# A change to a kernel

A Trainium2 kernel in Tile. Each change is traced through the code before it is run; then its result is given, and at the end why.

## The reference

~~~python
import jax, jax.numpy as jnp
from jax import lax
import numpy as np
D_MODEL = 1024
BATCH = 1
SEQ = 1024
DEPTH = 1
SB_HEADS = 8
SB_HEAD_DIM = 64
SB_WIDTH = SB_HEADS * SB_HEAD_DIM
Q_BLOCK = 128
CONV_GROUPS = 8
CONV_GROUP_DIM = 64
CONV_WIDTH = CONV_GROUPS * CONV_GROUP_DIM
CONV_KSIZE = 3
N_BRANCHES = 2
N_GROUPS = 4
EXPERTS_PER_GROUP = 8
N_EXPERTS = N_GROUPS * EXPERTS_PER_GROUP
TOP_K_IN_GROUP = 2
D_EXPERT = 256
NORM_EPS = 1e-6
IN_SIZES = (SB_WIDTH, SB_WIDTH, SB_WIDTH, CONV_WIDTH, CONV_WIDTH, CONV_WIDTH, D_MODEL, D_MODEL)
IN_PROJ_WIDTH = sum(IN_SIZES)
IN_SPLITS = tuple(int(s) for s in np.cumsum(IN_SIZES)[:-1])
kernel_name = "hybrid_stickbreak_shortconv_hmoe"
def rms_norm(x, g):
    xf = x.astype(jnp.float32)
    y = xf * lax.rsqrt(jnp.mean(xf * xf, axis=-1, keepdims=True) + NORM_EPS)
    return (y * g.astype(jnp.float32)).astype(x.dtype)
def stick_breaking_attention(q, k, v):
    B, H, S, dh = q.shape
    n_blocks = S // Q_BLOCK
    scale = SB_HEAD_DIM ** -0.5
    kf = k.astype(jnp.float32)
    vf = v.astype(jnp.float32)
    key_pos = jnp.arange(S)
    def one_block(i):
        start = i * Q_BLOCK
        qb = lax.dynamic_slice_in_dim(q, start, Q_BLOCK, axis=2).astype(jnp.float32)
        z = jnp.einsum('bhqd,bhkd->bhqk', qb, kf) * scale
        q_pos = start + jnp.arange(Q_BLOCK)
        mask = key_pos[None, :] < q_pos[:, None]
        neg_log_1m_beta = jnp.where(mask, jax.nn.softplus(z), 0.0)
        tail = lax.cumsum(neg_log_1m_beta, axis=3, reverse=True) - neg_log_1m_beta
        a = jnp.where(mask, jnp.exp(jax.nn.log_sigmoid(z) - tail), 0.0)
        return jnp.einsum('bhqk,bhkd->bhqd', a, vf)
    out = lax.map(one_block, jnp.arange(n_blocks))
    out = jnp.transpose(out, (1, 0, 3, 2, 4)).reshape(B, S, H * dh)
    return out.astype(q.dtype)
def short_conv_mixer(b_gate, c_gate, u, conv_w):
    S = u.shape[1]
    cu = c_gate * u
    cu_pad = jnp.pad(cu, ((0, 0), (CONV_KSIZE - 1, 0), (0, 0)))
    y = conv_w[0] * cu_pad[:, 0:S]
    for j in range(1, CONV_KSIZE):
        y = y + conv_w[j] * cu_pad[:, j:j + S]
    return b_gate * y
def hierarchical_moe(h, w_rg, b_rg, w_re, b_re, w_gate, w_up, w_down):
    N = h.shape[0]
    hf = h.astype(jnp.float32)
    g_logits = hf @ w_rg.astype(jnp.float32) + b_rg.astype(jnp.float32)
    g_prob = jax.nn.softmax(g_logits, axis=-1)
    _, g_idx = lax.top_k(g_logits, 1)
    g_w = jnp.take_along_axis(g_prob, g_idx, axis=-1)
    e_logits = (hf @ w_re.astype(jnp.float32) + b_re.astype(jnp.float32)).reshape(N, N_GROUPS, EXPERTS_PER_GROUP)
    e_in_group = jnp.take_along_axis(e_logits, g_idx[:, :, None], axis=1)[:, 0]
    top_v, top_i = lax.top_k(e_in_group, TOP_K_IN_GROUP)
    top_w = jax.nn.softmax(top_v, axis=-1)
    within = jnp.sum(jax.nn.one_hot(top_i, EXPERTS_PER_GROUP, dtype=jnp.float32) * top_w[..., None], axis=1)
    combine = (jax.nn.one_hot(g_idx[:, 0], N_GROUPS, dtype=jnp.float32)[:, :, None]
               * within[:, None, :] * g_w[:, :, None]).astype(h.dtype)
    y = jnp.zeros_like(h)
    for g in range(N_GROUPS):
        sl = slice(g * EXPERTS_PER_GROUP, (g + 1) * EXPERTS_PER_GROUP)
        act = jax.nn.silu(jnp.einsum('nd,edf->nef', h, w_gate[sl])) * jnp.einsum('nd,edf->nef', h, w_up[sl])
        act = act * combine[:, g, :, None]
        y = y + jnp.einsum('nef,efd->nd', act, w_down[sl])
    return y
def setup_inputs(seed: int = 0) -> dict:
    key = jax.random.key(seed)
    ks = jax.random.split(key, 20)
    f32 = jnp.float32
    nrm = lambda k, shape, fan_in: jax.random.normal(k, shape, f32) * (fan_in ** -0.5)
    gain = lambda k, shape: 1.0 + 0.05 * jax.random.normal(k, shape, f32)
    return {
        "x": jax.random.normal(ks[0], (BATCH, SEQ, D_MODEL), f32),
        "norm_mix_g": gain(ks[1], (DEPTH, D_MODEL)),
        "w_in": nrm(ks[2], (DEPTH, D_MODEL, IN_PROJ_WIDTH), D_MODEL),
        "q_norm_g": gain(ks[3], (DEPTH, SB_HEAD_DIM)),
        "k_norm_g": gain(ks[4], (DEPTH, SB_HEAD_DIM)),
        "conv_w": nrm(ks[5], (DEPTH, CONV_KSIZE, CONV_WIDTH), CONV_KSIZE),
        "w_sb_branch": nrm(ks[6], (DEPTH, SB_WIDTH, D_MODEL), SB_WIDTH),
        "w_conv_branch": nrm(ks[7], (DEPTH, CONV_WIDTH, D_MODEL), CONV_WIDTH),
        "w_out": nrm(ks[8], (DEPTH, D_MODEL, D_MODEL), D_MODEL),
        "norm_ffn_g": gain(ks[9], (DEPTH, D_MODEL)),
        "w_router_group": nrm(ks[10], (DEPTH, D_MODEL, N_GROUPS), D_MODEL),
        "b_router_group": 0.01 * jax.random.normal(ks[11], (DEPTH, N_GROUPS), f32),
        "w_router_expert": nrm(ks[12], (DEPTH, D_MODEL, N_EXPERTS), D_MODEL),
        "b_router_expert": 0.01 * jax.random.normal(ks[13], (DEPTH, N_EXPERTS), f32),
        "w_gate_e": nrm(ks[14], (DEPTH, N_EXPERTS, D_MODEL, D_EXPERT), D_MODEL),
        "w_up_e": nrm(ks[15], (DEPTH, N_EXPERTS, D_MODEL, D_EXPERT), D_MODEL),
        "w_down_e": nrm(ks[16], (DEPTH, N_EXPERTS, D_EXPERT, D_MODEL), D_EXPERT),
    }
def reference(x, norm_mix_g, w_in, q_norm_g, k_norm_g, conv_w, w_sb_branch, w_conv_branch,
              w_out, norm_ffn_g, w_router_group, b_router_group, w_router_expert,
              b_router_expert, w_gate_e, w_up_e, w_down_e):
    B, S, D = x.shape
    for l in range(DEPTH):
        h = rms_norm(x, norm_mix_g[l])
        proj = h @ w_in[l]
        q, k, v, c_b, c_c, c_u, g_a, g_b = jnp.split(proj, IN_SPLITS, axis=-1)
        q = rms_norm(q.reshape(B, S, SB_HEADS, SB_HEAD_DIM), q_norm_g[l]).transpose(0, 2, 1, 3)
        k = rms_norm(k.reshape(B, S, SB_HEADS, SB_HEAD_DIM), k_norm_g[l]).transpose(0, 2, 1, 3)
        v = v.reshape(B, S, SB_HEADS, SB_HEAD_DIM).transpose(0, 2, 1, 3)
        branch_a = stick_breaking_attention(q, k, v) @ w_sb_branch[l]
        branch_b = short_conv_mixer(c_b, c_c, c_u, conv_w[l]) @ w_conv_branch[l]
        merged = jax.nn.sigmoid(g_a) * branch_a + jax.nn.sigmoid(g_b) * branch_b
        x = x + merged @ w_out[l]
        h2 = rms_norm(x, norm_ffn_g[l]).reshape(B * S, D)
        y = hierarchical_moe(h2, w_router_group[l], b_router_group[l], w_router_expert[l],
                             b_router_expert[l], w_gate_e[l], w_up_e[l], w_down_e[l])
        x = x + y.reshape(B, S, D)
    return x
_drawn_inputs = setup_inputs
def setup_inputs(seed=0):
    import zlib
    import numpy as np
    out = dict(_drawn_inputs(seed))
    spreads = {}
    factors = {'q_norm_g': 2.741, 'k_norm_g': 3.267, 'b_router_group': 4.12, 'b_router_expert': 3.675}
    for name, (base, spread) in spreads.items():
        noise = np.random.default_rng([zlib.crc32(name.encode()), seed]).standard_normal(out[name].shape)
        drawn = base * np.exp(spread * noise) if base else spread * noise
        out[name] = __import__('jax').numpy.asarray(drawn.astype(out[name].dtype))
    for name, factor in factors.items():
        out[name] = (out[name] * factor).astype(out[name].dtype)
    return out
~~~

## The kernel

This version passes the check below. Parts that the changes do not touch are left out, as marked.

~~~python
from contextlib import ExitStack
import concourse.bass as bass
import concourse.tile as tile
from concourse import mybir
from concourse._compat import with_exitstack
import concourse._compat as _compat
def _warn_once_fixed(msg, *args, **kwargs):
    pass
_compat.warn_once_per_call_stack = _warn_once_fixed
_compat.log.warn_once_per_call_stack = _warn_once_fixed
try:
    bass.log.warn_once_per_call_stack = _warn_once_fixed
except Exception:
    pass
F32 = mybir.dt.float32
F32R = mybir.dt.float32r
BF16 = mybir.dt.bfloat16
I32 = mybir.dt.int32
AF = mybir.ActivationFunctionType
OP = mybir.AluOpType
AX = mybir.AxisListType
D = 1024
N = 1024
NH = 8
DH = 64
NE = 32
DE = 256
EPS = 1e-6
SLOTS = 96
NEG = -1.0e30
# ... lines 31 to 37 left out
):
    nc = tc.nc
    V, S, G, T, Y = nc.vector, nc.scalar, nc.gpsimd, nc.tensor, nc.sync
    ctx.enter_context(tc.manual_schedule())
    def pool(name, side="left", bufs=1, space=None):
        kw = dict(space=space) if space is not None else dict(reuse_waits="tile")
        return tc.alloc_tile_pool(name=name, bufs=bufs, side=side, **kw)
    consts = pool("consts")
    psum = pool("psum", space=bass.MemoryType.PSUM)
    dram = pool("dram", space=bass.MemoryType.DRAM)
    PS = psum.tile([128, 8, 512], F32, name="PS")
    h2d = dram.tile([N, D], F32, name="h2d")
    x2 = x.rearrange("b n d -> (b n) d")
    win = w_in[0]
    def mm(o, a, b, start, stop):
        T.matmul(o, a, b, start=start, stop=stop)
    def mm3(o, aH, aL, bH, bL, start, stop):
        mm(o, aH, bH, start, False)
        mm(o, aH, bL, False, False)
        mm(o, aL, bH, False, stop)
    def bcast_row(ap, n):
        return bass.AP(tensor=ap.tensor, offset=ap.offset, ap=[[0, 128], [1, n]])
    wp = pool("wp")
    WH = wp.tile([128, 3072], F32R, name="WH")
    WL = wp.tile([128, 3072], F32R, name="WL")
# ... lines 63 to 66 left out
    VT0 = vtp.tile([128, 8, 2, 128], F32R, name="vt0")
    hTp = pool("hT")
    hH = hTp.tile([128, 8, N], F32R, name="hH")
    hL = hTp.tile([128, 8, N], F32R, name="hL")
    xp = pool("xp", side="right")
    XT = [xp.tile([128, D], F32, name=f"x{t}") for t in range(8)]
    XN = [xp.tile([128, D], F32, name=f"xn{t}") for t in range(2)]
    xsq = xp.tile([128, D], F32, name="xsq")
    rows = consts.tile([28, 128], F32, name="rows")
    gq = consts.tile([128, 2, DH], F32, name="gq")
    Y.dma_start(XT[0], x2[0:128, :])
    Y.dma_start(rows[0:8], norm_mix_g[0].rearrange("(k p) -> k p", p=128))
    Y.dma_start(rows[8:20], conv_w[0].rearrange("j (b c) -> (j b) c", c=128))
    Y.dma_start(rows[20:28], norm_ffn_g[0].rearrange("(k p) -> k p", p=128))
    jp = xp.tile([128, 256], F32, name="jp")
    G.iota(jp, pattern=[[1, 256]], base=0, channel_multiplier=-1, allow_small_or_imprecise_dtypes=True)
    identF = consts.tile([128, 128], F32, name="identF")
    V.tensor_scalar(identF, jp[:, 0:128], 0.0, None, op0=OP.is_equal)
    cols = consts.tile([128, 28], F32, name="cols")
    T.transpose(PS[:, 7, 0:28], rows, identF[0:28, 0:28])
    V.tensor_copy(cols, PS[:, 7, 0:28])
    g1 = cols[:, 0:8]
    identR = consts.tile([128, 128], F32R, name="identR")
    identB = consts.tile([128, 128], BF16, name="identB")
    maskB = consts.tile([128, 256], BF16, name="maskB")
    beforeB = consts.tile([128, 128], BF16, name="beforeB")
    onesB = consts.tile([128, 128], BF16, name="onesB")
    gqk = consts.tile([128, DH], F32, name="gqk")
    def more_consts():
        V.tensor_copy(identR, identF)
        V.tensor_copy(identB, identF)
        V.tensor_scalar(maskB, jp, 0.0, NEG, op0=OP.is_ge, op1=OP.mult)
        V.tensor_scalar(beforeB, jp[:, 0:128], 0.0, None, op0=OP.is_gt)
        V.memset(onesB, 1.0)
        V.scalar_tensor_tensor(gqk, gq[:, 0], DH ** -0.5, gq[:, 1], op0=OP.mult, op1=OP.mult)
    def cw(j, b):
        return cols[:, 8 + 4 * j + b:9 + 4 * j + b]
    nrA = consts.tile([128, 16], F32, name="nrA")
    nrM = consts.tile([128, 16], F32, name="nrM")
    def rsqrt(y, ss, n, count, V=V):
        m, a = nrM[:, :n], nrA[:, :n]
        V.tensor_scalar(m, ss, 1.0 / count, EPS, op0=OP.mult, op1=OP.add)
        V.tensor_scalar(y.bitcast(I32), m.bitcast(I32), -0.5, float(0x5F3759DF), op0=OP.mult, op1=OP.add)
        for _ in range(3):
            V.tensor_mul(a, y, y)
            if V is G:
                V.tensor_mul(a, a, m)
                V.tensor_scalar(a, a, -0.5, 1.5, op0=OP.mult, op1=OP.add)
                V.tensor_mul(y, a, y)
            else:
                V.scalar_tensor_tensor(a, a, -0.5, m, op0=OP.mult, op1=OP.mult)
                V.scalar_tensor_tensor(y, a, 1.5, y, op0=OP.add, op1=OP.mult)
    WR = {}
    def w3_load(idx, kk, v=None):
        base, i = (0, idx) if idx < 4 else (1536, idx - 4)
        v = brp.tile([128, 1024], F32, name="br")[:, 0:768] if v is None else v
        v = v.rearrange("p (k j c) -> p k j c", k=2, j=3)
        for a in range(2):
            k = 2 * kk + a
            src = win[k * 128:(k + 1) * 128, base:base + 1536].rearrange("p (j c) -> p j c", j=3)
            Y.dma_start(v[:, a], src[:, :, i * 128:(i + 1) * 128])
        WR[idx, kk] = v
    def w3_split(idx, k):
        r = WR[idx, k // 2][:, k % 2]
        S.activation(WH3[:, k], r, AF.Copy, scale=g1[:, k:k + 1])
        V.scalar_tensor_tensor(WL3[:, k], r, g1[:, k:k + 1], WH3[:, k], op0=OP.mult, op1=OP.subtract)
        if idx and k in (1, 3):
            w3_load(idx, k // 2 + 2)
    xss = xp.tile([128, 8], F32, name="xss")
    xrs = xp.tile([128, 8], F32, name="xrs")
    def norm1s(t):
        S.activation(xsq, XT[t], AF.Square, accum_out=xss[:, t:t + 1])
        rsqrt(xrs[:, t:t + 1], xss[:, t:t + 1], 1, D, V if t == 0 else G)
    def norm1x(t):
        V.tensor_scalar(XN[t % 2], XT[t], xrs[:, t:t + 1], None, op0=OP.mult)
    def norm1b(t, n=1):
        xn = XN[t % 2]
        pb = PS[:, 2 * (t % 2):2 * (t % 2) + 2, :].rearrange("p b (k c) -> p (b k) c", c=128)
        tsl = slice(t * 128, (t + 1) * 128)
        for i in range(n):
            ks = slice(8 // n * i, 8 // n * (i + 1))
            for k in range(8 // n * i, 8 // n * (i + 1)):
                T.transpose(pb[:, k], xn[:, k * 128:(k + 1) * 128], identF)
            S.activation(hH[:, ks, tsl], pb[:, ks], AF.Copy)
            V.tensor_sub(hL[:, ks, tsl], pb[:, ks], hH[:, ks, tsl])
    FN1, FN2 = 4, 2
    LAG = 2
    PREP = [(0, 4, 6), (2, 8, 10), (8, 13, 16), (16, 20, 23), (24, 28, 31), (31, 36, 39), (41, 46, 49), (56, 61, 63)]
    ep = pool("ep")
    raw = ep.tile([128, 8, 256], F32, name="raw")
    qsq = ep.tile([128, 2, 256], F32, name="qsq")
    qss = ep.tile([128, 8, 4], F32, name="qss")
    qrs = ep.tile([128, 8, 4], F32, name="qrs")
    SETS = [ep.tile([128, 3, N], F32R, name=f"set{i}") for i in range(2)]
    VT = [VT0, ep.tile([128, 8, 2, 128], F32R, name="vt1")]
    ST = [ep.tile([128, 2, 384], F32R, name=f"st{i}") for i in range(2)]
    class Fill:
        def __init__(self):
            self.q, self.post, self.debt, self.slot = [], [], 0.0, 0
        def run(self, cost):
            self.debt += cost
            self.slot += 1
            while self.debt > 0:
                held = set()
                for i, (fn, c, blocked, kind) in enumerate(self.q):
                    if kind not in held:
                        if not blocked():
                            break
                        held.add(kind)
                    if len(held) == 2:
                        i = len(self.q)
                        break
                else:
                    i = len(self.q)
                if i == len(self.q):
                    self.debt = 0.0
                    return
                del self.q[i]
                fn()
                self.debt -= c
        def flush(self):
            todo, self.post = self.post, []
            for f in todo:
                f()
        def until(self, cond):
            while not cond():
                self.flush()
                if not cond():
                    self.run(max(0.01, 0.01 - self.debt))
    fill = Fill()
    busy = {}
    staged, wready = {}, {}
    prepped, scored, done = set(), set(), set()
    def early(since, lag):
        return since is None or fill.slot < since + lag
    def never():
        return False
    def w3_next(p, k):
        w3_split(p, k)
        wready[p, k] = fill.slot
    def qkv_mm(p, t, k, b):
        o = PS[:, b, 0:384]
        tsl = slice(t * 128, (t + 1) * 128)
        mm3(o, hH[:, k, tsl], hL[:, k, tsl], WH[:, k * 384:(k + 1) * 384],
            WL[:, k * 384:(k + 1) * 384], k == 0, k == 7)
        if t == 6 and k < 2:
            w3_load(p + 1, k)
        if t == 7:
            fill.post.append(lambda: w3_next(p + 1, k))
        if k == 7:
            busy[b] = None
            fill.post.append(lambda: qkv_out(p, t, b))
    def qkv_out(p, t, b):
        vt = VT[p % 2]
        done.add((p, t))
        o = PS[:, b, 0:384]
        busy[b] = fill.slot
        if p:
            assert (2 * p - 2, t // 2) in staged and (2 * p - 1, t // 2) in staged
        S.activation(raw[:, t], o[:, 0:256], AF.Copy)
        S.activation(qsq[:, t % 2], o[:, 0:256], AF.Square)
        pv = o[:, 256:384].rearrange("p (h d) -> p h d", h=2)
        vf = vt[:, t].rearrange("p h d -> p (h d)")
        vh = bass.AP(tensor=vf.tensor, offset=vf.offset, ap=[vf.ap[0], [192, 2], [1, 64]])
        vl = bass.AP(tensor=vf.tensor, offset=vf.offset + 64, ap=[vf.ap[0], [64, 2], [1, 64]])
        S.activation(vh, pv, AF.Copy)
        V.tensor_sub(vl, pv, vh)
        V.tensor_reduce(qss[:, t], qsq[:, t % 2].rearrange("p (g d) -> p g d", d=64), axis=AX.X, op=OP.add)
        if t % 2 == 1:
            h2_ = slice(t - 1, t + 1)
            rs = qrs[:, h2_].rearrange("p t g -> p (t g)")
            rsqrt(rs, qss[:, h2_].rearrange("p t g -> p (t g)"), 8, DH, G)
            rv = raw[:, h2_].rearrange("p t (g d) -> p (t g) d", d=64)
            G.tensor_mul(rv, rv, rs[:, :, None].to_broadcast([128, 8, 64]))
            for a in range(2):
                qv = raw[:, t - 1 + a, 0:128].rearrange("p (g d) -> p g d", d=64)
                G.tensor_mul(qv, qv, gqk[:, None, :].to_broadcast([128, 2, 64]))
    def prep_stage(h, bt):
        c = 64 * (h % 2)
        t0 = 2 * bt
        st = ST[bt % 2]
        staged[h, bt] = fill.slot
        qn = raw[:, t0:t0 + 2, c:c + 64]
        S.activation(st[:, :, 0:64], qn, AF.Copy)
        V.tensor_sub(st[:, :, 64:128], qn, st[:, :, 0:64])
        kn = raw[:, t0:t0 + 2, 128 + c:192 + c][:, :, None, :].to_broadcast([128, 2, 2, 64])
        kh = st[:, :, 128:256].rearrange("p t (u d) -> p t u d", u=2)
        kl = st[:, :, 256:384].rearrange("p t (u d) -> p t u d", u=2)
        S.activation(kh, kn, AF.Copy)
        V.tensor_sub(kl, kn, kh)
    def prep_tr(h, bt, a):
        st = ST[bt % 2]
        pb = PS[:, 7, 0:384].rearrange("p (j c) -> p j c", j=3)
        for j in range(3):
            T.transpose(pb[:, j].bitcast(F32R), st[:, a, j * 128:(j + 1) * 128], identR)
        busy[7] = None
        fill.post.append(lambda: prep_out(h, bt, a))
    def prep_out(h, bt, a):
        assert h < 2 or h - 2 in scored
        pb = PS[:, 7, 0:384].rearrange("p (j c) -> p j c", j=3)
        tsl = slice((2 * bt + a) * 128, (2 * bt + a + 1) * 128)
        S.activation(SETS[h % 2][:, :, tsl], pb, AF.Copy)
        busy[7] = fill.slot
        if a == 1:
            prepped.add((h, bt))
    def stream(p, main):
        ev = {}
        def prep_at(h, bt, i0, i1, i2):
            if 0 <= h < NH:
                ev.setdefault(i0, []).append((lambda: fill.post.append(lambda: prep_stage(h, bt)), 0.0, never, 1))
                for i, a in ((i1, 0), (i2, 1)):
                    ev.setdefault(i, []).append((lambda a=a: prep_tr(h, bt, a), 0.16,
                                                 lambda: early(busy.get(7, 0), LAG) or early(staged.get((h, bt)), LAG), 1))
        prep_at(2 * p, 3, *PREP[0])
        for bt in range(4):
            prep_at(2 * p + 1, bt, *PREP[1 + bt])
        for bt in range(3):
            prep_at(2 * p + 2, bt, *PREP[5 + bt])
        i = 0
        for it in main:
            yield from ev.pop(i, [])
            yield it
            i += 1
        for i in sorted(ev):
            yield from ev[i]
    def qkv_items(p, banks):
        for t in range(8):
            b = banks[t % len(banks)]
            for k in range(8):
                yield (lambda t=t, k=k, b=b: qkv_mm(p, t, k, b), 0.49,
                       lambda t=t, k=k, b=b: (k == 0 and early(busy.get(b, 0), 1) or t == 0 and p and early(wready.get((p, k)), 1)
                                              or p and k == 7 and not {(2 * p - 2, t // 2), (2 * p - 1, t // 2)} <= set(staged)), 0)
    def conv_items(banks):
        for n, (j, half) in enumerate((j, half) for j in (1, 2, 0) for half in range(2)):
            b = banks[n % len(banks)]
            for k in range(8):
                yield (lambda j=j, half=half, b=b, k=k: conv_mm(j, half, b, k), 0.65,
                       lambda n=n, b=b, k=k: (k == 0 and early(busy.get(b, 0), 1) or n == 0 and early(wready.get((4, k)), 1)
                                              or k == 7 and (NH - 1, min(n, 3)) not in staged), 0)
    def conv_mm(j, half, b, k):
        hs = slice(half * 512, (half + 1) * 512)
        mm3(PS[:, b, :], WH3[:, k, j, :], WL3[:, k, j, :], hH[:, k, hs], hL[:, k, hs], k == 0, k == 7)
        if k == 7:
            busy[b] = None
            fill.post.append(lambda: conv_out(j, half, b))
    def conv_out(j, half, b):
        hs = slice(half * 512, (half + 1) * 512)
        ps = PS[:, b, :]
        busy[b] = fill.slot
        rf = raw.rearrange("p t c -> p (t c)")
        cc, cu = rf[:, 0:N], rf[:, N:2 * N]
        vf = VT0.rearrange("p t h d -> p (t h d)")
        if j == 1:
            S.activation(cc[:, hs], ps, AF.Copy)
        elif j == 2:
            V.tensor_mul(cu[:, hs], cc[:, hs], ps)
            if half:
                conv_taps(V, cc, cu, 0)
        else:
            V.tensor_mul(cc[:, hs], cc[:, hs], ps)
            S.activation(vf[:, hs], cc[:, hs], AF.Copy)
            V.tensor_sub(vf[:, N + half * 512:N + (half + 1) * 512], cc[:, hs], vf[:, hs])
    def conv_taps(E, y, cu, b):
        E.tensor_scalar(y, cu, cw(2, b), None, op0=OP.mult)
        E.scalar_tensor_tensor(y[:, 1:N], cu[:, 0:N - 1], cw(1, b), y[:, 1:N], op0=OP.mult, op1=OP.add)
        E.scalar_tensor_tensor(y[:, 2:N], cu[:, 0:N - 2], cw(0, b), y[:, 2:N], op0=OP.mult, op1=OP.add)
    def att_units(h):
        us = []
        for i in range(4):
            w = [256, 512, 256, 512][i]
            cm = 1 if i >= 2 else 0
            for c in range(cm, -1, -1):
                us.append((h, i, c, w if c == cm else 512, c == cm))
        return us
    state = {"sp": 0, "n": 0}
    def s1(n, u):
        h, i, c, w, diag = u
        st = SETS[h % 2]
        z = PS[:, 0:2, 0:w]
        for j in range(2):
            t = 2 * i + j
            zj = z[:, j]
            qs = st[:, 0, t * 128:(t + 1) * 128]
            for v in range(2):
                mm(zj, qs, st[:, 1 + v, 512 * c:512 * c + w], v == 0, v == 1 and not diag)
            if diag:
                if j == 0:
                    mm(zj[:, w - 256:w], identB, maskB, False, True)
                else:
                    mm(zj[:, w - 128:w], identB, maskB[:, 0:128], False, True)
        if (i, c) == (3, 0):
            scored.add(h)
        P, B = PT[n % 2], BT[n % 3]
        S.activation(P[:, :, 0:w], z, AF.Sigmoid, scale=-1.0)
        S.activation(B[:, :, 0:w], z, AF.Sigmoid)
    def s2_scan(n, u):
        h, i, c, w, diag = u
        P = PT[n % 2]
        if diag:
            V.memset(P[:, :, w:w + 1], 1.0)
        for j in range(2):
            pr = P[:, j, 0:w][:, ::-1]
            V.tensor_tensor_scan(pr, pr, pr, 1.0 if diag else P[:, j, w:w + 1], op0=OP.mult, op1=OP.bypass)
        if c:
            V.tensor_copy(PT[(n + 1) % 2][:, :, 512:513], P[:, :, 0:1])
    def s2_mul(n, u):
        w = u[3]
        P, B = PT[n % 2], BT[n % 3]
        V.tensor_mul(B[:, :, 0:w], B[:, :, 0:w], P[:, :, 1:w + 1])
    def s3(n, u, nxt, nxt2, budget):
        h, i, c, w, diag = u
        B = BT[n % 3]
        vt = VT[(h // 2) % 2]
        av = PS[:, 6, 0:256]
        hl = []
        for sp in range(w // 256):
            tr = 4 + state["sp"] % 2
            ahl = AHL[state["sp"] % 3]
            state["sp"] += 1
            for sj in range(2):
                for j in range(2):
                    T.transpose(PS[:, tr, (sj * 2 + j) * 128:(sj * 2 + j + 1) * 128],
                                B[:, j, (sp * 2 + sj) * 128:(sp * 2 + sj + 1) * 128], identF)
            S.activation(ahl[:, 0], PS[:, tr], AF.Copy)
            hl.append((tr, ahl))
        tr, ahl = hl[0]
        V.tensor_sub(ahl[:, 1], PS[:, tr], ahl[:, 0])
        fill.run(budget / 3)
        if nxt2:
            s1(n + 2, nxt2)
        if nxt:
            s2_scan(n + 1, nxt)
        for tr, ahl in hl[1:]:
            V.tensor_sub(ahl[:, 1], PS[:, tr], ahl[:, 0])
        if nxt:
            s2_mul(n + 1, nxt)
        fill.flush()
        fill.run(budget / 3)
        for sp, (tr, ahl) in enumerate(hl):
            for sj in range(2):
                s = 4 * c + 2 * sp + sj
                for v in range(2):
                    mm(av, vt[:, s, h % 2, :], ahl[:, v, sj * 256:(sj + 1) * 256],
                       diag and sp == 0 and sj == 0 and v == 0,
                       c == 0 and sp == w // 256 - 1 and sj == 1 and v == 1)
        if c == 0:
            m = slice(64 * (h % 2), 64 * (h % 2) + 64)
            o = slice(64 - 64 * (h % 2), 128 - 64 * (h % 2))
            S.activation(AVT[m], av[o], AF.Copy)
            V.tensor_add(attF[m, h // 2, i * 256:(i + 1) * 256], av[m], AVT[m])
        fill.flush()
        fill.run(budget / 3)
    def load_x1(t):
        Y.dma_start(XT[t], x2[t * 128:(t + 1) * 128, :])
    rawf = raw.rearrange("p t c -> p (t c)")
    w3_load(0, 0)
    w3_load(0, 1)
    load_x1(1)
    w3_load(0, 2, rawf[:, 0:768])
    w3_load(0, 3, rawf[:, 768:1536])
    load_x1(2)
    for a, g in enumerate((q_norm_g, k_norm_g)):
        Y.dma_start(gq[:, a], bcast_row(g, DH))
    for t in range(3, 8):
        load_x1(t)
    norm1s(0)
    norm1x(0)
    for k in range(4):
        w3_split(0, k)
    norm1s(1)
    norm1b(0, 2)
    for k in range(4, 8):
        w3_split(0, k)
    norm1s(2)
    fill.q += stream(-1, qkv_items(0, [4, 5, 6]))
    def fill_n(n):
        n = len(fill.q) - n
        while len(fill.q) > n:
            fill.run(max(0.01, 0.01 - fill.debt))
    norm1x(1)
    for t in range(8):
        fill_n(4 if t == 0 else 2)
        if t + 1 < 8:
            norm1b(t + 1)
        if t + 3 < 8:
            norm1s(t + 3)
        if t == 0:
            more_consts()
        fill_n(4)
        if t + 2 < 8:
            norm1x(t + 2)
        if t < 7:
            fill.until(lambda: (0, t) in done)
    xp.release()
    attp = pool("attF", side="right")
    attF = attp.tile([128, 4, N], F32, name="attF")
    ap = pool("ap")
    PT = [ap.tile([128, 2, 516], F32, name=f"pt{i}") for i in range(2)]
    BT = [ap.tile([128, 2, 512], F32, name=f"bt{i}") for i in range(3)]
    AHL = [ap.tile([128, 2, 512], F32R, name=f"ahl{i}") for i in range(3)]
    AVT = ap.tile([128, 256], F32, name="avt")
    UN = []
    for h in range(NH):
        UN += att_units(h)
    cost = {256: 0.55, 512: 1.0}
    per_pair = 2 * sum(cost[u[3]] for u in att_units(0))
    FILL = 40.0
    def unit(n):
        return UN[n] if n < len(UN) else None
    fill.q += stream(0, qkv_items(1, [2, 3]))
    fill.until(lambda: {(0, 0), (0, 1)} <= prepped)
    s1(0, UN[0])
    s1(1, UN[1])
    fill.flush()
    fill_n(FN1)
    s2_scan(0, UN[0])
    s2_mul(0, UN[0])
    fill.flush()
    fill_n(FN2)
    for n, u in enumerate(UN):
        h = u[0]
        if n and h % 2 == 0 and UN[n - 1][0] != h:
            p = h // 2
            fill.q += stream(p, qkv_items(p + 1, [2, 3]) if p < 3 else conv_items([2, 3]))
        nx2 = unit(n + 2)
        if nx2:
            fill.until(lambda: all((nx2[0], bt) in prepped for bt in range(nx2[1] + 1)))
        s3(n, u, unit(n + 1), nx2, FILL * cost[u[3]] / per_pair)
    fill.until(lambda: not fill.q and not fill.post)
    ap.release()
    ep.release()
    hTq = hTp
    hlp = pool("hlp")
    aH = hlp.tile([128, 4, N], F32R, name="aH")
    aL = hlp.tile([128, 4, N], F32R, name="aL")
    c3 = hlp.tile([128, 2, 3, N], F32R, name="c3")
    v0 = VT0.rearrange("p t h d -> p (t h d)")
    cH = [v0[:, 0:N]] + [c3[:, 0, b] for b in range(3)]
    cL = [v0[:, N:2 * N]] + [c3[:, 1, b] for b in range(3)]
    class Job:
        pass
    jobs = []
    def job(src, nk, gain, mH, mL, post):
        j = Job()
        j.src, j.nk, j.gain, j.mH, j.mL, j.post = src, nk, gain, mH, mL, post
        j.slot = len(jobs) % 3
        jobs.append(j)
    def job_load(j):
        nk = j.nk
        rt = brp.tile([128, 1024], F32, name="br")
        r = rt.rearrange("p (k c) -> p k c", c=128)
        Y.dma_start(r[:, 0:nk], j.src.rearrange("(k p) c -> p k c", p=128))
        j.wH = WH[:, j.slot * 1024:(j.slot + 1) * 1024].rearrange("p (k c) -> p k c", c=128)
        j.wL = WL[:, j.slot * 1024:(j.slot + 1) * 1024].rearrange("p (k c) -> p k c", c=128)
        if j.gain:
            for k in range(nk):
                S.activation(j.wH[:, k], r[:, k], AF.Copy, scale=g1[:, k:k + 1])
                V.scalar_tensor_tensor(j.wL[:, k], r[:, k], g1[:, k:k + 1], j.wH[:, k],
                                       op0=OP.mult, op1=OP.subtract)
        else:
            S.activation(j.wH[:, 0:nk], r[:, 0:nk], AF.Copy)
            V.tensor_sub(j.wL[:, 0:nk], r[:, 0:nk], j.wH[:, 0:nk])
    def job_mm(j, pair):
        for k in range(j.nk):
            seq = ((j.wH, j.mH), (j.wH, j.mL), (j.wL, j.mH))
            for q, (w, m) in enumerate(seq):
                for half in range(2):
                    mm(PS[:, 2 * pair + half, :], w[:, k], m[k][:, half * 512:(half + 1) * 512],
                       k == 0 and q == 0, k == j.nk - 1 and q == 2)
        j.post(PS[:, 2 * pair:2 * pair + 2, :].rearrange("p b c -> p (b c)"))
    hHk = [hH[:, k] for k in range(8)]
    hLk = [hL[:, k] for k in range(8)]
    aHk = [aH[:, k] for k in range(4)]
    aLk = [aL[:, k] for k in range(4)]
    cp = pool("cp", bufs=2)
    cst = {}
    def conv_jobs(b):
        def post_c(ps):
            cst["cc"] = cp.tile([128, N], F32, name="cc")
            S.activation(cst["cc"], ps, AF.Copy)
        def post_u(ps):
            cu = cp.tile([128, N], F32, name="cu")
            V.tensor_mul(cu, cst["cc"], ps)
            conv_taps(V, cst["cc"], cu, b)
        def post_b(ps):
            y = cst["cc"]
            V.tensor_mul(y, y, ps)
            S.activation(cH[b], y, AF.Copy)
            V.tensor_sub(cL[b], y, cH[b])
        for base, post in ((2048, post_c), (2560, post_u), (1536, post_b)):
            c0 = base + b * 128
            job(win[:, c0:c0 + 128], 8, True, hHk, hLk, post)
    mst = {}
    mjobs = []
    def merge_jobs(b):
        blk = slice(b * 128, (b + 1) * 128)
        def post_gb(ps):
            S.activation(mst["mg"][:, :, b, :], ps.rearrange("p (t c) -> p t c", c=128), AF.Sigmoid)
        def post_bb(ps):
            mg = mst["mg"][:, :, b, :]
            V.tensor_mul(mg, mg, ps.rearrange("p (t c) -> p t c", c=128))
        def post_ga(ps):
            mst[b] = mst["mp"].tile([128, N], F32, name="sga")
            S.activation(mst[b], ps, AF.Sigmoid)
        def post_ba(ps):
            V.tensor_mul(mst[b], mst[b], ps)
            mg = mst["mg"][:, :, b, :]
            (G if b < 6 else V).tensor_add(mg, mg, mst[b].rearrange("p (t c) -> p t c", c=128))
# ... lines 575 to 595 left out
    OW = {}
    hHf = hH.rearrange("p k n -> p (k n)")
    hLf = hL.rearrange("p k n -> p (k n)")
    MHL = [hLf[:, i * 2048:(i + 1) * 2048].rearrange("p (v b c) -> p v b c", v=2, b=8) for i in (1, 2)]
    MHL.append(VT0.rearrange("p t h d -> p (t h d)").rearrange("p (v b c) -> p v b c", v=2, b=8))
    def out_w(k):
        r = brp.tile([128, 1024], F32, name="br")
        Y.dma_start(r, w_out[0][k * 128:(k + 1) * 128, :])
        if k < 3:
            sl = slice(1024 * ((len(jobs) + k) % 3), 1024 * ((len(jobs) + k) % 3) + 1024)
            OW[k] = (WH[:, sl], WL[:, sl])
        else:
            v = hHf[:, (k - 3) * 2048:(k - 2) * 2048] if k < 7 else hLf[:, 0:2048]
            OW[k] = (v[:, 0:1024], v[:, 1024:2048])
        S.activation(OW[k][0], r, AF.Copy)
        V.tensor_sub(OW[k][1], r, OW[k][0])
    def merged_hl(t, b0=0, b1=8):
        m = MHL[t % 3]
        S.activation(m[:, 0, b0:b1], MG[:, t, b0:b1], AF.Copy)
        V.tensor_sub(m[:, 1, b0:b1], MG[:, t, b0:b1], m[:, 0, b0:b1])
    NCJ = 9
    for n, j in enumerate(jobs):
        if n == NCJ:
            cp.release()
            mgp = pool("mgp", side="right")
            MG = mgp.tile([128, 8, 8, 128], F32, name="mg")
            mst["mg"] = MG
            mst["mp"] = pool("mp", side="right", bufs=2)
        left = len(jobs) - n
        if left > 2:
            job_load(jobs[n + 2])
# ... lines 627 to 637 left out
        elif left == 1:
            out_w(1)
            for t in range(2):
                merged_hl(t, 6, 7)
        job_mm(j, (n - len(jobs)) % 4)
    OUT_K = (3, 4, 5, 6, 0, 1, 2, 7)
    for t in range(2):
# ... lines 645 to 649 left out
    OHA = rc.tile([128, NE], F32, name="oha")
    OHB = rc.tile([128, NE], BF16, name="ohb")
    RK = rc.tile([128, 16], F32, name="rk")
    GE = rc.tile([128, 16], F32, name="ge")
    iot = rc.tile([128, 128], F32, name="iot")
    G.iota(iot, pattern=[[1, 128]], base=0, channel_multiplier=0, allow_small_or_imprecise_dtypes=True)
    iog = rc.tile([128, 4, 8], F32, name="iog")
    G.iota(iog, pattern=[[1, 4], [0, 8]], base=0, channel_multiplier=0, allow_small_or_imprecise_dtypes=True)
    tok = rc.tile([128, 8], F32, name="tok")
    G.iota(tok, pattern=[[128, 8]], base=1, channel_multiplier=1, allow_small_or_imprecise_dtypes=True)
    dumpc = rc.tile([128, 1], F32, name="dumpc")
    G.iota(dumpc, pattern=[[0, 1]], base=N + 1, channel_multiplier=1, allow_small_or_imprecise_dtypes=True)
    idx = rc.tile([128, NE], I32, name="idx")
    slw = rc.tile([128, 2, NE], F32, name="slw")
    wsl, rsl = slw[:, 0], slw[:, 1]
    TW = rc.tile([128, 16, 3], F32, name="TW")
    incl = rc.tile([128, NE], F32, name="incl")
    nxi = rc.tile([1, 1], I32, name="nxi")
# ... lines 668 to 674 left out
    CH = []
    lst = {"n": 0}
    def load_chunk(r, i, wg, wu, wd, Y=Y):
        if i < 4:
            v = r.rearrange("p (k j c) -> p k j c", k=2, j=2)
            for j, w in enumerate((wg, wu)):
                Y.dma_start(v[:, :, j], w[i * 256:(i + 1) * 256].rearrange("(k p) c -> p k c", p=128))
        else:
            Y.dma_start(r, wd[(i - 4) * 128:(i - 3) * 128])
    def load_upto(n, ring=0, Y=Y):
        while lst["n"] < min(n, len(chunks)):
            e, i = chunks[lst["n"]]
            load_chunk(CH[lst["n"] % (ring or len(chunks))], i, w_gate_e[0, e], w_up_e[0, e], w_down_e[0, e], Y)
            lst["n"] += 1
    NCA, NCB, NPRE = 6, 13, 4
    NC = NCA + 14 + NCB
    cha = pool("cha", side="right")
    CH += [cha.tile([128, 1024], F32, name=f"cha{i}") for i in range(NCA)]
    xop = pool("xop", side="right")
    XR = [xop.tile([128, D], F32, name=f"xr{i}") for i in range(4)]
    HX = [xop.tile([128, D], F32, name=f"hx{i}") for i in range(2)]
    X1T = xop.tile([128, 8, 128], F32, name="x1t")
    g2 = xop.tile([128, D], F32, name="g2")
    op = pool("op", side="right")
    sqj = op.tile([128, D], BF16, name="sqj")
    n2s = op.tile([128, 16], F32, name="n2s")
    n2r = op.tile([128, 8], F32, name="n2r")
    wr = op.tile([128, 8, 36], F32, name="wrt")
    rb = op.tile([128, 36], F32, name="rb")
    LG = [op.tile([128, 40], F32, name=f"lg{i}") for i in range(2)]
    def load_x(t):
        Y.dma_start(XR[t % 4], x2[t * 128:(t + 1) * 128, :])
# ... lines 707 to 721 left out
    def out_mm(t, k, halves=(0, 1)):
        m, (wh, wl) = MHL[t % 3], OW[k]
        for half in halves:
            hs = slice(half * 512, (half + 1) * 512)
            mm3(PS[:, 2 * (t % 2) + half, :], m[:, 0, k], m[:, 1, k], wh[:, hs], wl[:, hs],
                k == OUT_K[0], k == OUT_K[-1])
    sm = pool("sm", side="right", bufs=2)
    RNK = PS[:, 6, 64:96]
    TAB = PS[0:SLOTS, 7, 0:NE]
    TABW = PS[0:SLOTS, 5, 0:2 * NE]
    pb = PS[:, 4, :].rearrange("p (k c) -> p k c", c=128)
    st = {}
    def add_x(t, half):
        hs = slice(half * 512, (half + 1) * 512)
        xr = XR[t % 4][:, hs]
        V.tensor_add(xr, xr, PS[:, 2 * (t % 2) + half, :])
        S.activation(sqj[:, hs], xr, AF.Square, accum_out=n2s[:, 2 * t + half:2 * t + half + 1])
    def put_x(t, half):
        tsl, hs = slice(t * 128, (t + 1) * 128), slice(half * 512, (half + 1) * 512)
        G.tensor_mul(HX[t % 2][:, hs], XR[t % 4][:, hs], g2[:, hs])
        Y.dma_start(h2d[tsl, hs], HX[t % 2][:, hs])
        Y.dma_start(out[tsl, hs], XR[t % 4][:, hs])
    def norm2(t, E):
        ss = n2s[:, 2 * t:2 * t + 1]
        E.tensor_add(ss, ss, n2s[:, 2 * t + 1:2 * t + 2])
        rsqrt(n2r[:, t:t + 1], ss, 1, D, E)
    def tr_x(t, half):
        xr = XR[t % 4]
        for k in range(4):
            kk = 4 * half + k
            T.transpose(pb[:, k], xr[:, kk * 128:(kk + 1) * 128], identF)
        S.activation(X1T[:, 4 * half:4 * half + 4], pb, AF.Copy)
    def route(t):
# ... lines 755 to 760 left out
        m8 = sm.tile([128, 2, 8], F32, name="m8")
        i8 = sm.tile([128, 2, 8], mybir.dt.uint32, name="i8")
        s = sm.tile([128, 12], F32, name="s")
        pen = sm.tile([128, NE], F32, name="pen")
        OH = sm.tile([128, 2, NE], F32, name="OH")
        ohs = sm.tile([128, NE], BF16, name="ohs")
        tw = sm.tile([128, 2, 3, NE], F32, name="tw")
# ... lines 768 to 795 left out
    def rank(t):
# ... lines 797 to 802 left out
        R = sm.tile([128, 2, SLOTS], F32, name="R")
        pr = sm.tile([128, 2, NE], F32, name="pr")
# ... lines 805 to 812 left out
    def table(t):
        R, tw = st.pop(t)
        for c in range(2):
            i = 2 * t + c
            mm(TAB, R[:, c], tw[:, c, 0], i == 0, i == 15)
        for c in range(2):
            i = 2 * t + c
            mm(TABW, R[:, c], tw[:, c, 1:3].rearrange("p a e -> p (a e)"), i == 0, i == 15)
# ... lines 821 to 823 left out
    CH += [brp.tile([128, 1024], F32, name="br") for _ in range(2)]
# ... lines 825 to 827 left out
    def sched(t, n):
        for f, a in EV.get((t, n), ()):
            f(*a)
    EV = {}
    def at(t, n, f, *a):
        EV.setdefault((t, n), []).append((f, a))
    def stages(t, a, b, c, d, e):
        at(*a, tr_x, t, 0)
        at(*b, tr_x, t, 1)
        at(*c, route, t)
        at(*d, rank, t)
        at(*e, table, t)
# ... lines 840 to 844 left out
    def finish(t):
        for half in range(2):
            add_x(t, half)
        norm2(t, G)
        for half in range(2):
            put_x(t, half)
# ... lines 851 to 866 left out
    for half in range(2):
        for n, k in enumerate(OUT_K):
            out_mm(t, k, (half,))
            if n % 2:
                sched(t, 4 * half + n // 2)
            if half and n == 1:
                tr_x(7, 0)
        add_x(7, half)
# ... lines 875 to 881 left out
    t2 = sm.tile([128, NE], F32, name="t2")
# ... lines 883 to 885 left out
    ext = rc.tile([128, NE], F32, name="ext")
    cnt = rc.tile([128, NE], F32, name="cnt")
    def count_slots():
        mm(RNK, onesB, OHB, True, True)
        V.tensor_copy(cnt, RNK)
        V.memset(ext, 0.0)
        for r in range(1, (N - 1) // SLOTS + 1):
            V.scalar_tensor_tensor(ext, cnt, float(SLOTS * r), ext, op0=OP.is_gt, op1=OP.add)
        V.tensor_tensor_scan(incl, ext, ext, 0.0, op0=OP.add, op1=OP.bypass)
        V.tensor_copy(nxi, incl[0:1, NE - 1:NE])
# ... lines 896 to 899 left out
    XE = [XR[i][0:SLOTS] for i in range(3)]
    XET = [me.tile([128, 2, 8, SLOTS], F32R, name=f"xet{i}") for i in range(2)]
    YE = [XR[3][0:SLOTS], me.tile([SLOTS, D], F32, name="ye")]
    SG = [me.tile([SLOTS, DE], F32, name="sg")] * 2
    AC = [me.tile([SLOTS, DE], F32, name=f"ac{i}") for i in range(2)]
    ACT_ = [me.tile([128, 2, 2, SLOTS], F32R, name=f"act{i}") for i in range(2)]
    HW = [(WH[:, i * 1024:(i + 1) * 1024], WL[:, i * 1024:(i + 1) * 1024]) for i in range(3)]
# ... lines 907 to 909 left out
    CH += [chb.tile([128, 1024], F32, name=f"chb{i}") for i in range(NCB)]
    load_upto(NCA + 14 + NPRE, NC)
    gate = dram.tile([1, 16], F32, name="gate")
    def gather(e):
        G.indirect_dma_start(out=XE[e % 3][:, :], out_offset=None, in_=h2d[:, :],
                             in_offset=bass.IndirectOffsetOnAxis(ap=idx[0:SLOTS, e:e + 1], axis=0),
                             bounds_check=N - 1, oob_is_err=False)
    split = {}
    cst2 = {"n": 0, "h": 0}
    def split_chunk(r, key):
        wh, wl = HW[cst2["h"] % len(HW)]
        cst2["h"] += 1
        S.activation(wh, r, AF.Copy)
        V.tensor_sub(wl, r, wh)
        split[key] = (wh, wl)
    def split_upto(n):
        while cst2["n"] < min(n, len(chunks)):
            e, i = chunks[cst2["n"]]
            split_chunk(CH[cst2["n"] % NC], (e, i))
            cst2["n"] += 1
            load_upto(cst2["n"] + NC, NC)
    def expert_mm(e, i, xt, at, o):
        wh, wl = split.pop((e, i))
        if i < 4:
            for kk in range(2):
                k = 2 * i + kk
                cs = slice(kk * 512, (kk + 1) * 512)
                mm3(o, xt[:, 0, k], xt[:, 1, k], wh[:, cs], wl[:, cs], k == 0, k == 7)
        else:
            k = i - 4
            for half in range(2):
                hs = slice(half * 512, (half + 1) * 512)
                mm3(PS[0:SLOTS, 2 + half, :], at[:, 0, k], at[:, 1, k], wh[:, hs], wl[:, hs], k == 0, k == 1)
    def xT(e):
        xe = XE[e % 3]
        xt = XET[e % 2]
        for half in range(2):
            pb = PS[:, 4 + half, 0:4 * SLOTS].rearrange("p (k c) -> p k c", c=SLOTS)
            for k in range(4):
                kk = half * 4 + k
                T.transpose(pb[:, k], xe[:, kk * 128:(kk + 1) * 128], identF[0:SLOTS, 0:SLOTS])
            S.activation(xt[:, 0, half * 4:half * 4 + 4], pb, AF.Copy)
            V.tensor_sub(xt[:, 1, half * 4:half * 4 + 4], pb, xt[:, 0, half * 4:half * 4 + 4])
    pos = {"n": 0}
    def gateup(e):
        xt = XET[e % 2]
        o = PS[0:SLOTS, e % 2, :]
        for i in range(4):
            expert_mm(e, i, xt, None, o)
            pos["n"] += 1
            split_upto(pos["n"] + 3)
        sg, ac = SG[e % 2], AC[e % 2]
        S.activation(sg, o[:, 0:DE], AF.Silu, scale=rsl[0:SLOTS, e:e + 1])
        V.scalar_tensor_tensor(ac, o[:, DE:2 * DE], wsl[0:SLOTS, e:e + 1], sg, op0=OP.mult, op1=OP.mult)
    def aT(e):
        ac, at = AC[e % 2], ACT_[e % 2]
        pb = PS[:, 6, 0:2 * SLOTS].rearrange("p (k c) -> p k c", c=SLOTS)
        for k in range(2):
            T.transpose(pb[:, k], ac[:, k * 128:(k + 1) * 128], identF[0:SLOTS, 0:SLOTS])
        S.activation(at[:, 0], pb, AF.Copy)
        V.tensor_sub(at[:, 1], pb, at[:, 0])
    def down(e):
        at, ye = ACT_[e % 2], YE[e % 2]
        for k in range(2):
            expert_mm(e, 4 + k, None, at, None)
            pos["n"] += 1
            split_upto(pos["n"] + 3)
        S.activation(ye, PS[0:SLOTS, 2:4, :].rearrange("p b c -> p (b c)"), AF.Copy)
        G.indirect_dma_start(out=out[:, :], out_offset=bass.IndirectOffsetOnAxis(ap=idx[0:SLOTS, e:e + 1], axis=0),
                             in_=ye[:, :], in_offset=None, compute_op=OP.add)
# ... lines 980 to 998 left out
    ROT = [lp.tile([128, SLOTS], F32, name=f"ro{i}") for i in range(2)]
    cj = lp.tile([128, 1], F32, name="cj")
    le = lp.tile([128, 2, NE], F32, name="le")
    es = lp.tile([128, 4], F32, name="es")
    ei = lp.tile([1, 1], I32, name="ei")
    rr = lp.tile([128, 2, 16], F32, name="rr")
    ix = lp.tile([128, 1], I32, name="ix")
    wx = lp.tile([128, 5], F32, name="wx")
# ... lines 1007 to 1049 left out
_INS = ['x', 'norm_mix_g', 'w_in', 'q_norm_g', 'k_norm_g', 'conv_w', 'w_sb_branch', 'w_conv_branch',
        'w_out', 'norm_ffn_g', 'w_router_group', 'b_router_group', 'w_router_expert', 'b_router_expert',
        'w_gate_e', 'w_up_e', 'w_down_e']
def kernel(**inputs):
# ... lines 1054 to 1060 left out
    for name in _INS:
        a = _np.ascontiguousarray(inputs[name])
        arrays[f"in_{name}_dram"] = a
        args.append(nc.dram_tensor(f"in_{name}_dram", a.shape, _mybir.dt.from_np(a.dtype), kind="ExternalInput").ap())
    args.append(nc.dram_tensor("out_0_dram", (N + 128, D), _mybir.dt.float32, kind="ExternalOutput").ap())
    with _tile.TileContext(nc) as tc:
        tile_hybrid_block(tc, *args)
    r = _run(nc, [arrays], core_ids=[0])
    return r.results[0]["out_0_dram"][:N].reshape(1, N, D)
~~~

## The check

Each version is built for the chip and then run in the instruction-level simulator with its race detector on. The run must end, and the outputs must be finite and agree with the reference within bounds. A version can fail by a data race, a semaphore race, a deadlock, NaN or inf, wrong values, a read of memory that it has not written, or a refusal by the build. The simulator fills memory that was never written with NaN and refuses most reads of bytes that still belong to an earlier tile. Tile gives a tile its slot at its first write; tiles of one tag take their slots in the order in which the code first writes them, while other ready work may be reordered; a deadlock over slots is found when the kernel is built.

## Change 1, to the kernel above

~~~diff
--- before.py
+++ after.py
@@ -149,8 +149,9 @@
                 T.transpose(pb[:, k], xn[:, k * 128:(k + 1) * 128], identF)
             S.activation(hH[:, ks, tsl], pb[:, ks], AF.Copy)
             V.tensor_sub(hL[:, ks, tsl], pb[:, ks], hH[:, ks, tsl])
+        fill.clk += 0.86
     FN1, FN2 = 4, 2
-    LAG = 2
+    LAG = (3,4,1.5,1.5)
     PREP = [(0, 4, 6), (2, 8, 10), (8, 13, 16), (16, 20, 23), (24, 28, 31), (31, 36, 39), (41, 46, 49), (56, 61, 63)]
     ep = pool("ep")
     raw = ep.tile([128, 8, 256], F32, name="raw")
@@ -162,10 +163,9 @@
     ST = [ep.tile([128, 2, 384], F32R, name=f"st{i}") for i in range(2)]
     class Fill:
         def __init__(self):
-            self.q, self.post, self.debt, self.slot = [], [], 0.0, 0
+            self.q, self.post, self.debt, self.clk = [], [], 0.0, 0.0
         def run(self, cost):
             self.debt += cost
-            self.slot += 1
             while self.debt > 0:
                 held = set()
                 for i, (fn, c, blocked, kind) in enumerate(self.q):
@@ -184,6 +184,7 @@
                 del self.q[i]
                 fn()
                 self.debt -= c
+                self.clk += c
         def flush(self):
             todo, self.post = self.post, []
             for f in todo:
@@ -192,18 +193,21 @@
             while not cond():
                 self.flush()
                 if not cond():
+                    n = len(self.q)
                     self.run(max(0.01, 0.01 - self.debt))
+                    if len(self.q) == n:
+                        self.clk += 0.2
     fill = Fill()
     busy = {}
     staged, wready = {}, {}
     prepped, scored, done = set(), set(), set()
     def early(since, lag):
-        return since is None or fill.slot < since + lag
+        return since is None or fill.clk < since + lag
     def never():
         return False
     def w3_next(p, k):
         w3_split(p, k)
-        wready[p, k] = fill.slot
+        wready[p, k] = fill.clk
     def qkv_mm(p, t, k, b):
         o = PS[:, b, 0:384]
         tsl = slice(t * 128, (t + 1) * 128)
@@ -220,7 +224,7 @@
         vt = VT[p % 2]
         done.add((p, t))
         o = PS[:, b, 0:384]
-        busy[b] = fill.slot
+        busy[b] = fill.clk
         if p:
             assert (2 * p - 2, t // 2) in staged and (2 * p - 1, t // 2) in staged
         S.activation(raw[:, t], o[:, 0:256], AF.Copy)
@@ -245,7 +249,7 @@
         c = 64 * (h % 2)
         t0 = 2 * bt
         st = ST[bt % 2]
-        staged[h, bt] = fill.slot
+        staged[h, bt] = fill.clk
         qn = raw[:, t0:t0 + 2, c:c + 64]
         S.activation(st[:, :, 0:64], qn, AF.Copy)
         V.tensor_sub(st[:, :, 64:128], qn, st[:, :, 0:64])
@@ -266,7 +270,7 @@
         pb = PS[:, 7, 0:384].rearrange("p (j c) -> p j c", j=3)
         tsl = slice((2 * bt + a) * 128, (2 * bt + a + 1) * 128)
         S.activation(SETS[h % 2][:, :, tsl], pb, AF.Copy)
-        busy[7] = fill.slot
+        busy[7] = fill.clk
         if a == 1:
             prepped.add((h, bt))
     def stream(p, main):
@@ -276,7 +280,7 @@
                 ev.setdefault(i0, []).append((lambda: fill.post.append(lambda: prep_stage(h, bt)), 0.0, never, 1))
                 for i, a in ((i1, 0), (i2, 1)):
                     ev.setdefault(i, []).append((lambda a=a: prep_tr(h, bt, a), 0.16,
-                                                 lambda: early(busy.get(7, 0), LAG) or early(staged.get((h, bt)), LAG), 1))
+                                                 lambda: early(busy.get(7, 0), LAG[0]) or early(staged.get((h, bt)), LAG[1]), 1))
         prep_at(2 * p, 3, *PREP[0])
         for bt in range(4):
             prep_at(2 * p + 1, bt, *PREP[1 + bt])
@@ -294,14 +298,14 @@
             b = banks[t % len(banks)]
             for k in range(8):
                 yield (lambda t=t, k=k, b=b: qkv_mm(p, t, k, b), 0.49,
-                       lambda t=t, k=k, b=b: (k == 0 and early(busy.get(b, 0), 1) or t == 0 and p and early(wready.get((p, k)), 1)
+                       lambda t=t, k=k, b=b: (k == 0 and early(busy.get(b, 0), LAG[2]) or t == 0 and p and early(wready.get((p, k)), LAG[3])
                                               or p and k == 7 and not {(2 * p - 2, t // 2), (2 * p - 1, t // 2)} <= set(staged)), 0)
     def conv_items(banks):
         for n, (j, half) in enumerate((j, half) for j in (1, 2, 0) for half in range(2)):
             b = banks[n % len(banks)]
             for k in range(8):
                 yield (lambda j=j, half=half, b=b, k=k: conv_mm(j, half, b, k), 0.65,
-                       lambda n=n, b=b, k=k: (k == 0 and early(busy.get(b, 0), 1) or n == 0 and early(wready.get((4, k)), 1)
+                       lambda n=n, b=b, k=k: (k == 0 and early(busy.get(b, 0), LAG[2]) or n == 0 and early(wready.get((4, k)), LAG[3])
                                               or k == 7 and (NH - 1, min(n, 3)) not in staged), 0)
     def conv_mm(j, half, b, k):
         hs = slice(half * 512, (half + 1) * 512)
@@ -312,7 +316,7 @@
     def conv_out(j, half, b):
         hs = slice(half * 512, (half + 1) * 512)
         ps = PS[:, b, :]
-        busy[b] = fill.slot
+        busy[b] = fill.clk
         rf = raw.rearrange("p t c -> p (t c)")
         cc, cu = rf[:, 0:N], rf[:, N:2 * N]
         vf = VT0.rearrange("p t h d -> p (t h d)")
@@ -356,6 +360,7 @@
                     mm(zj[:, w - 128:w], identB, maskB[:, 0:128], False, True)
         if (i, c) == (3, 0):
             scored.add(h)
+        fill.clk += 0.85 * w / 512
         P, B = PT[n % 2], BT[n % 3]
         S.activation(P[:, :, 0:w], z, AF.Sigmoid, scale=-1.0)
         S.activation(B[:, :, 0:w], z, AF.Sigmoid)
@@ -389,6 +394,7 @@
                                 B[:, j, (sp * 2 + sj) * 128:(sp * 2 + sj + 1) * 128], identF)
             S.activation(ahl[:, 0], PS[:, tr], AF.Copy)
             hl.append((tr, ahl))
+            fill.clk += 0.43
         tr, ahl = hl[0]
         V.tensor_sub(ahl[:, 1], PS[:, tr], ahl[:, 0])
         fill.run(budget / 3)
@@ -409,6 +415,7 @@
                     mm(av, vt[:, s, h % 2, :], ahl[:, v, sj * 256:(sj + 1) * 256],
                        diag and sp == 0 and sj == 0 and v == 0,
                        c == 0 and sp == w // 256 - 1 and sj == 1 and v == 1)
+        fill.clk += 0.85 * w / 512
         if c == 0:
             m = slice(64 * (h % 2), 64 * (h % 2) + 64)
             o = slice(64 - 64 * (h % 2), 128 - 64 * (h % 2))
@@ -442,7 +449,11 @@
     def fill_n(n):
         n = len(fill.q) - n
         while len(fill.q) > n:
+            m = len(fill.q)
             fill.run(max(0.01, 0.01 - fill.debt))
+            if len(fill.q) == m:
+                fill.flush()
+                fill.clk += 0.2
     norm1x(1)
     for t in range(8):
         fill_n(4 if t == 0 else 2)
@@ -470,7 +481,7 @@
         UN += att_units(h)
     cost = {256: 0.55, 512: 1.0}
     per_pair = 2 * sum(cost[u[3]] for u in att_units(0))
-    FILL = 40.0
+    FILL = 44.0
     def unit(n):
         return UN[n] if n < len(UN) else None
     fill.q += stream(0, qkv_items(1, [2, 3]))
~~~

### Trace

1. The diff, in its order.
- `norm1b` adds 0.86 to `fill.clk`; no buffer changes.
- `LAG` becomes `(3,4,1.5,1.5)`.
- `Fill` loses `slot` and gains `clk`. `run` no longer counts calls; it adds the cost of each popped item.
- `until` adds 0.2 when nothing was popped.
- `early`, `wready`, `busy` and `staged` use `clk`. They gate PSUM banks 2 to 7, `WH3`/`WL3`, `ST` and `raw`.
- Prep transposes use `LAG[0]` and `LAG[1]`; the qkv and conv items use `LAG[2]` and `LAG[3]`.
- `s1` and `s3` add clock amounts.
- `fill_n` flushes and adds 0.2 when nothing was popped.
- `FILL` goes from 40 to 44.
No tile, shape, pool or operand changes. Only the order in which the Python code emits instructions moves.

2. Names. `fill.clk` is used in `norm1b`, which is defined before `fill = Fill()`, but its first call, `norm1b(0, 2)`, comes after that line. `__init__` sets `self.clk` to 0.0. No `fill.slot` and no scalar use of `LAG` remains in the printed lines. This closes.

3. Do the loops end? In `until`, a run that pops nothing adds 0.2, so every finite lag expires, and `flush` clears entries of `busy` that are None. `fill_n` now does both as well. The first phase queues 64 qkv items and 9 prep events. At t = 7 the eight qkv items of t = 7 remain, and 2 + 4 are asked for. No endless loop shows here.

4. The clock before the first fill. The calls are `norm1s(0)`, `norm1x(0)`, the splits, `norm1s(1)`, `norm1b(0, 2)`, more splits and `norm1s(2)`. Only `norm1b` touches the clock, and its `+=` stands outside the `for i in range(n)` loop, so it counts once. At `fill.q += stream(-1, qkv_items(0, [4, 5, 6]))` the clock reads 0.86. `norm1x(1)` adds nothing. The loop then calls `fill_n(4)`.

5. First trip of `run`. The head item is t = 0, k = 0, b = 4, p = 0. Its test is `k == 0 and early(busy.get(b, 0), LAG[2])`. `busy` is empty, so this is `early(0, 1.5)`: 0.86 < 1.5 is True, and the item is blocked. Before the change `run` had already raised `slot` to 1, and 1 < 0 + 1 is False, so the item was issued at once. The first main item now stalls, which it did not before.

6. What does `run` do on such a stall? Kind 0 enters `held`, and the scan goes on. The other kind 0 entries are skipped. For `stream(-1, …)` the heads -2 and -1 fail `0 <= h < NH`, so the first kind 1 entry is the one that `prep_at(0, 0, 31, 36, 39)` put before main index 31: `(lambda: fill.post.append(lambda: prep_stage(h, bt)), 0.0, never, 1)`. Its predicate is `never`, which returns False, so the entry is not blocked. The scan breaks there, deletes the entry and runs it. `prep_stage(0, 0)` is now in `post`, ahead of every qkv product. Could a later test still hold it back? `prep_stage` has no guard on `done`; it was held back only by its place in the queue.

7. The same `run` goes on, because the cost was 0.0 and `debt` is still 0.01. Main is blocked again. The next kind 1 entry is `prep_tr(0, 0, 0)`, with `early(busy.get(7, 0), 3)`: 0.86 < 3, blocked. Both kinds are held, so `debt` becomes 0 and the run returns. The queue went from 73 to 72 entries, so this pass of `fill_n` does not flush.

8. Second pass of `fill_n`: 72 > 69, so `run` is called and both kinds are still blocked. The length is unchanged, so the new `fill.flush()` runs. `prep_stage(0, 0)` is emitted here, with `staged[0, 0] = 0.86`. It reads `raw[:, 0:2, 0:64]` and `raw[:, 0:2, 128:192]`. The clock then goes 1.06, 1.26, 1.46, 1.66, and only now is `qkv_mm(0, 0, 0, 4)` issued.

9. What does `raw` hold at that point? `w3_load(0, 2, rawf[:, 0:768])` and `w3_load(0, 3, rawf[:, 768:1536])` used it as a landing buffer for `w_in`. The tiles `raw[:, 0:2]` are flat elements 0 to 511, inside the first 768. The bytes are therefore written and belong to the same tile, so the read is neither of unwritten memory nor of another tile. It returns weight values. `qkv_out(0, 0)` and `qkv_out(0, 1)`, which should supply q and k, are emitted later. Tile's dependency tracking orders their writes after this read, so no race arises either; the order itself is the wrong one.

10. Is the stage repeated? The entry was deleted in step 6, and `prep_at` made one per (h, bt). `ST[0]` therefore keeps the split weights until `prep_tr(0, 0, 0)` and `prep_tr(0, 0, 1)`. These wait for clock 4.86 and for their places in the queue, then transpose `ST[0]`, and `prep_out` copies it to `SETS[0][:, :, 0:256]`. `prep_stage(0, 2)`, the next user of `ST[0]`, comes after them in kind order. Nothing restores the q and k of tokens 0 to 255 of head 0.

11. Do the later stages jump as well? For t = 1, bank 5 gives `early(0, 1.5)` with the clock above 1.66, so it is not blocked. At t = 3, bank 4 has `busy` from t = 0, about sixteen items of 0.49 earlier. No further main stall shows in this phase, so (0, 1) and (0, 2) keep their places. Step 10 stands for one stage.

12. Effect. `s1` for head 0 uses `SETS[0]` slot 0 as q and slots 1 and 2 as k. For queries 0 to 255 both are raw slices of `w_in`, neither normalised nor multiplied by the gains, so z is close to 0 there, where the reference has scores of several units through gains near 2.7 and 3.3. All later queries see wrong keys at positions 0 to 255. The sigmoids stay finite. The error goes through `w_sb_branch`, the residual and the top-k routing.

13. The rest, briefly. The asserts on `staged` and `scored` in `qkv_out` and `prep_out` test recorded names, and `(0, 0)` is recorded, so they do not stop the build. In the later phases main stalls of 1.5 on banks 2 and 3 are possible too and can pull other stages forward; they were not traced, since the first case is already certain. `FILL` at 44 alters only the pacing.

14. Weighing. The early `prep_stage(0, 0)` follows from constants alone: 0.86 < 1.5, with a predicate that never blocks. It happens on every build, gives finite stale data, and is hidden from race and written-memory checks. The forecast is wrong values.

Verdict before the run: it gives wrong values (chance of passing: 4 in 100).

### Result

The version gave wrong values.

~~~text
output 0 (1, 1024, 1024): relative error 6.461e-02 (under 2e-2 is asked for); farthest at (0, 173, 656): -0.3463181257247925 for 1.2685378789901733
~~~

## Trying a fix

Steps 5 to 9 found this fault. `0.86 < 1.5` stalls the first qkv item, and `never` lets `prep_stage(0, 0)` split weights still lying in `raw`. Head 0's q and k for tokens 0 to 255 are then wrong, which fits 6.461e-02 and the farthest point at token 173.

~~~diff
--- before.py
+++ after.py
@@ -278,8 +278,10 @@
         def prep_at(h, bt, i0, i1, i2):
             if 0 <= h < NH:
-                ev.setdefault(i0, []).append((lambda: fill.post.append(lambda: prep_stage(h, bt)), 0.0, never, 1))
+                ev.setdefault(i0, []).append((lambda: fill.post.append(lambda: prep_stage(h, bt)), 0.0,
+                                              lambda: not {(h // 2, 2 * bt), (h // 2, 2 * bt + 1)} <= done, 1))
                 for i, a in ((i1, 0), (i2, 1)):
                     ev.setdefault(i, []).append((lambda a=a: prep_tr(h, bt, a), 0.16,
-                                                 lambda: early(busy.get(7, 0), LAG[0]) or early(staged.get((h, bt)), LAG[1]), 1))
+                                                 lambda: (h >= 2 and h - 2 not in scored or early(busy.get(7, 0), LAG[0])
+                                                          or early(staged.get((h, bt)), LAG[1])), 1))
         prep_at(2 * p, 3, *PREP[0])
         for bt in range(4):
~~~

Each stage now waits until both of its `qkv_out` calls are recorded in `done`, however long main stalls, and each prep transpose waits for the head that `prep_out` asserts in `scored`. The clock and lags stay. The new risk is a build loop that never ends, but each wait names only an earlier pair, an earlier item or an earlier head, so none closes a cycle. What remains is a fault in the shifted order of later phases, which was not traced in full. Chance of passing: 87 in 100.

The patched version passed the check.

The run confirms that the patched version builds, ends and agrees with the reference; it was not run on a chip. The first edit, the test on `done`, cures the fault by giving `prep_stage` a guard on its data. The second, on `scored`, begins with `h >= 2` and so does nothing for `(0, 0)`; neither edit was tested alone, so the need for the second is not proven. Clock, lags and `FILL = 44.0` stay. Given up is a stage's chance to fill a main stall before its `qkv_out` calls are recorded; `run` may then set `debt` to 0.

## Why change 1 failed

The rule comes from the code: an item that `run` may take past a blocked one needs a test on its data, or something else that keeps it behind the items that feed it. Once the head stalls, its queue place orders it only among the items of its own kind. `prep_stage` had only that place. Before the change `run` raised `slot` to 1 ahead of the first test, so `early(0, 1)` was False, main did not stall there, and the stage stayed behind the products that feed it. A chip would run the same wrong order and give wrong values.

The trace in hindsight. The forecast was right. Steps 4 to 8 decided it, and they hold: the starting clock, the entry with `never`, and the flush inside `fill_n`. Recounted: 64 products plus 9 prep events make 73 entries, one pop leaves 72, and the target is 69. Step 9 holds too: flat elements 0 to 511 lie inside the first 768, so no unwritten read was to be expected.

The first result settles that the build's asserts did not fire and that the error exceeds the bound. Step 13 left later stalls on banks 2 and 3 as a possibility; the message neither shows nor excludes them. The patched version keeps the lags of 1.5 and can stall there too, but a stage can no longer pass its own data. No deciding step leaned on left-out lines.

To carry over. When the clock behind a filler's lag tests changes, evaluate the first test with the clock's starting value, and check whether an entry that a blocked head lets through has any guard on its data besides its place in the queue.
